# A change to a kernel

A Trainium2 kernel in Tile. Each change is traced through the code before it is run; then its result is given, and at the end why.

## The inputs

From the reference program:

~~~python
D_MODEL = 1024
BATCH = 1
SEQ = 256
DEPTH = 1
MIX_WIDTH = D_MODEL
MLA_WIDTH = MIX_WIDTH // 2
RET_WIDTH = MIX_WIDTH - MLA_WIDTH
MLA_HEADS = 4
MLA_NOPE_DIM = 128
MLA_ROPE_DIM = 64
MLA_QK_DIM = MLA_NOPE_DIM + MLA_ROPE_DIM
MLA_V_DIM = MLA_WIDTH // MLA_HEADS
MLA_Q_RANK = 256
MLA_KV_RANK = 128
Q_BLOCK = 128
RET_HEADS = 4
RET_HEAD_DIM = RET_WIDTH // RET_HEADS
RET_CHUNK = 128
MEM_TOKENS = 256
CROSS_HEADS = 4
CROSS_HEAD_DIM = D_MODEL // CROSS_HEADS
N_GROUPS = 4
EXPERTS_PER_GROUP = 8
N_EXPERTS = N_GROUPS * EXPERTS_PER_GROUP
TOP_K = 2
EXPERT_FF = 256
ROPE_BASE = 10000.0
EPS = 1e-6
NEG_INF = -1e30
IN_SPLITS = (MLA_Q_RANK, MLA_KV_RANK, MLA_ROPE_DIM, RET_WIDTH, RET_WIDTH, RET_WIDTH, RET_WIDTH)
IN_COLS = sum(IN_SPLITS)
DEPTH_2 = 2
HEAD_DIM = 64
FOX_HEADS = 8
FOX_WIDTH = FOX_HEADS * HEAD_DIM
POOL_GROUPS = 4
POOL_WINDOWS = (2, 4, 8, 16)
POOL_WIDTH = D_MODEL - FOX_WIDTH
POOL_GROUP_DIM = POOL_WIDTH // POOL_GROUPS
RWKV_HEADS = D_MODEL // HEAD_DIM
def setup_inputs(seed=0):
    out = dict(first_inputs(seed))
    for name, value in second_inputs(seed + 1).items():
        if name != "x":
            out[name + "_2"] = value
    return out
def setup_inputs(seed=0):
    import zlib
    import numpy as np
    out = dict(_drawn_inputs(seed))
    spreads = {}
    factors = {'mla_q_norm_g': 7.082,
     'mla_kv_norm_g': 8.0,
     'mla_q_qk_g': 8.0,
     'mla_k_qk_g': 8.0,
     'ret_gn_g': 13.815,
     'cross_norm_g': 8.0,
     'mem_norm_g': 4.01,
     'cross_q_qk_g': 4.271,
     'cross_k_qk_g': 4.673,
     'hy_f_bias_2': 21.808,
     'hy_q_gain_2': 118.944,
     'hy_k_gain_2': 123.4,
     'rw_k_k_2': 200.0,
     'rw_ln_b_2': 200.0,
     'moe_norm_g': 8.0,
     'router_b_group': 8.0,
     'router_b_expert': 8.0,
     'ffn_norm_2': 3.246,
     'hy_pool_scale_2': 33.063,
     'rw_w0_2': 3.654,
     'rw_w1_2': 8.0,
     'rw_w2_2': 8.0,
     'rw_a0_2': 2.776,
     'rw_a1_2': 3.354,
     'rw_a2_2': 3.321,
     'rw_k_a_2': 20.662,
     'rw_r_k_2': 2.979,
     'rw_ln_w_2': 44.842}
    for name, (base, spread) in spreads.items():
        noise = np.random.default_rng([zlib.crc32(name.encode()), seed]).standard_normal(out[name].shape)
        drawn = base * np.exp(spread * noise) if base else spread * noise
        out[name] = __import__('jax').numpy.asarray(drawn.astype(out[name].dtype))
    for name, factor in factors.items():
        out[name] = (out[name] * factor).astype(out[name].dtype)
    return out
~~~

## The kernel

This version passes the check below. Parts that the changes do not touch are left out, as marked.

~~~python
import math
from contextlib import ExitStack
from itertools import chain
import numpy as np
import concourse.bass as bass
import concourse.tile as tile
from concourse import mybir
F32 = mybir.dt.float32
F32R = mybir.dt.float32r
I32 = mybir.dt.int32
AF = mybir.ActivationFunctionType
ALU = mybir.AluOpType
AX = mybir.AxisListType
PSUM = bass.MemoryType.PSUM
P = 128
# ... lines 16 to 22 left out
def make_consts():
# ... lines 24 to 37 left out
    c["incl"] = np.concatenate([(i[:, None] <= i[None, :]), np.ones((P, P))], axis=1).astype(f32)
    c["sel8"] = np.repeat(np.eye(8), P, axis=1).astype(f32)
    pool = []
    tt = np.arange(T)
# ... lines 42 to 58 left out
    c["sel"] = np.stack([i < 64, i >= 64], axis=1).astype(f32)
# ... lines 60 to 74 left out
ROWS = {
# ... lines 76 to 78 left out
    "rowD": ("hy_q_gain_2", "hy_k_gain_2", "hy_f_bias_2"),
    "rowF": ("rw_ln_w_2", "rw_ln_b_2"),
}
def pack(inp):
    r = {"cols": np.concatenate([np.asarray(inp[n]).reshape(-1, P).T for n, _ in COLS], axis=1)}
# ... lines 84 to 111 left out
class Norm:
    def __init__(self, b, x, gain, pool=None, tag="f"):
        self.b, self.x, self.gain = b, x, gain
        self.f = Feat(b, 8, tag, b.nf, pool)
        self.ss = b.small.tile([P, 2, 2], F32, name=b.nm("nss"))
    def half(self, c):
        b = self.b
        for i in range(2 * c, 2 * c + 2):
# ... lines 120 to 123 left out
            for k in range(2):
# ... lines 125 to 127 left out
                ins = b.nc.scalar.activation(f1, src, AF.Copy, scale=g)
                b.stt(f2, src, g, f1.bitcast(F32), ALU.mult, ALU.subtract)
        self.last = ins.ins
        with b.tc.issue_after(self.last):
            for t in range(2):
                b.act(b.junk()[:, :512], self.x[t][:, c * 512 : c * 512 + 512], AF.Square, accum_out=self.ss[:, t, c : c + 1])
    def factors(self):
        b = self.b
        s = b.t([P, 2], "ssn", 2)
        b.tt(s, self.ss[:, :, 0], self.ss[:, :, 1], ALU.add)
        r = b.rstd(s, 1.0 / D, EPS, b.small.tile([P, 2], F32, name=b.nm("rx")))
        return [r[:, t : t + 1] for t in range(2)]
    def head_eps(self):
        b = self.b
        s = b.t([P, 2], "ssn", 2)
        b.tt(s, self.ss[:, :, 0], self.ss[:, :, 1], ALU.add)
        e = b.small.tile([P, 2], F32, name=b.nm("he"))
        b.ts(e, s, EPS / D, EPS * EPS, ALU.mult, ALU.add)
        return [e[:, t : t + 1] for t in range(2)]
class Block:
    def __init__(self, ctx, tc, I, C, out, dbg=None, phases="ABCDEFG"):
        self.ctx, self.tc, self.nc, self.I, self.C, self.out = ctx, tc, tc.nc, I, C, out
# ... lines 150 to 154 left out
        self.small = e(tc.tile_pool(name="small", bufs=1))
# ... lines 156 to 163 left out
        if "A" in phases or "B" in phases:
            with tc.tile_pool(name="pM", bufs=1, reuse_waits="tile") as self.pm:
# ... lines 166 to 170 left out
                if "B" in phases:
                    if "C" in phases:
# ... lines 173 to 180 left out
        if "C" in phases:
# ... lines 182 to 214 left out
    def nm(self, s="t"):
        self.n += 1
        return f"{s}_{self.n}"
    def t(self, shape, tag, bufs=1, dt=F32):
        pool = self.small if shape[-1] * (shape[1] if len(shape) > 2 else 1) <= 32 else self.side or self.pp
        return pool.tile(list(shape), dt, tag=tag, bufs=bufs, name=self.nm(tag))
    def s2(self, n, p=P):
        return self.pp.tile([P, 512], F32, tag="s2", bufs=self.n2, name=self.nm("s2"))[:p, :n]
    def s4(self, n, p=P):
        return self.pp.tile([P, 1024], F32, tag="s4", bufs=self.n4, name=self.nm("s4"))[:p, :n]
# ... lines 225 to 227 left out
        return self.pb.tile([P, 512], F32, tag="ps", name=self.nm("ps"))[:p, :w]
# ... lines 229 to 243 left out
    def act(self, out, in_, func=AF.Copy, **kw):
        self.nc.scalar.activation(out, in_, func, **kw)
    def tt(self, out, a, b, op):
        self.nc.vector.tensor_tensor(out, a, b, op)
    def stt(self, out, a, s, b, op0=ALU.mult, op1=ALU.mult):
        self.nc.vector.scalar_tensor_tensor(out, a, s, b, op0, op1)
    def ts(self, out, a, s1, s2=None, op0=ALU.mult, op1=None):
        if op1 is None:
            self.nc.vector.tensor_scalar(out, a, s1, None, op0)
        else:
            self.nc.vector.tensor_scalar(out, a, s1, s2, op0, op1)
    def rstd(self, ssq, scale, eps, r=None):
        n = ssq.shape[1]
        v = self.t([P, 16], "rs_v", 4)[:, :n]
        self.ts(v, ssq, scale, eps, ALU.mult, ALU.add)
# ... lines 259 to 272 left out
    def split_to(self, a, b, src):
        self.nc.scalar.copy(a, src)
        self.tt(b, src, a.bitcast(F32), ALU.subtract)
    def vec_b(self, ap, n, tag="vb", bufs=1):
        v = self.pp.tile([P, n], F32, tag=tag, bufs=bufs, name=self.nm(tag))
        self.nc.gpsimd.dma_start(v, ap.partition_broadcast(P))
        return v
# ... lines 280 to 298 left out
    def lin_tm_g(self, f, w, c0, ncol, nk, evac, ts=(0, 1)):
        ps = {t: self.psa(ncol) for t in ts}
        step = min(nk, CW // ncol)
        for k0 in range(0, nk, step):
            kk = min(step, nk - k0)
            w12 = self.wsplit(self.wchunk(w, k0, kk, c0, ncol))
            for k in range(kk):
                for t in ts:
# ... lines 307 to 313 left out
            if k0 + step >= nk:
                for late in [evac(t, ps[t]) for t in ts]:
# ... lines 316 to 318 left out
    def lin_tm(self, *a):
        for _ in self.lin_tm_g(*a):
# ... lines 321 to 323 left out
    def fill(self, n):
        for _ in range(n):
            if next(self.fill_it, self) is self:
# ... lines 327 to 332 left out
    def consts(self):
        nc = self.nc
        base = self.cp.tile([P, 352], F32, name="base")
        nc.scalar.dma_start(base, self.C["base"])
# ... lines 337 to 354 left out
    def to_fm(self, src, nk, f, t, k0=0):
        for b in range(0, nk, 4):
# ... lines 357 to 360 left out
            pv = ps.rearrange("p (k c) -> p k c", k=m)
            self.split_to(*f.blk(k0 + b, m, t * P, (t + 1) * P), pv)
    def new_f(self, nk=8, tag="f", bufs=None):
        return Feat(self, nk, tag, bufs or self.nf)
    def norm_diag(self, x):
        out = []
        for t in range(2):
            ss = self.t([P, 1], "ss", 4)
            self.act(self.junk(), x[t], AF.Square, accum_out=ss)
            r = self.rstd(ss, 1.0 / D, EPS)
            dg = self.t([P, P], "diag", 2)
            self.ts(dg, self.ident, r)
# ... lines 373 to 379 left out
    def spread(self, rs):
        ps = self.psb(T)
        for t in range(2):
            dg = self.t([P, P], "diag", 2)
            self.nc.gpsimd.tensor_tensor(dg, self.ident, rs[t].broadcast_to([P, P]), ALU.mult)
# ... lines 385 to 388 left out
    def ssq_heads(self, src, H, W):
        ss = self.t([P, 16], "ssh", 4)[:, :H]
        if H == 2:
            for h in range(2):
                self.act(self.junk()[:, :W], src[:, h, :], AF.Square, accum_out=ss[:, h : h + 1])
            return ss
        sq = self.s2(512).rearrange("p (h w) -> p h w", h=H)
        self.act(sq, src, AF.Square)
        self.nc.vector.tensor_reduce(ss, sq, AX.X, ALU.add)
        return ss
    def rope_tables(self, rx):
# ... lines 400 to 407 left out
        for t in range(2):
            self.ts(ang[:, t, :], inv, posf[:, t : t + 1])
        kk = self.s2(2 * n).rearrange("p (t n) -> p t n", t=2)
        self.ts(kk, ang, 1.0 / (2 * math.pi))
        magic = 12582912.0
        self.ts(kk, kk, magic, op0=ALU.add)
        self.ts(kk, kk, magic, op0=ALU.subtract)
# ... lines 415 to 420 left out
        self.ts(ang, ang, lim, -lim, ALU.min, ALU.max)
# ... lines 422 to 426 left out
        self.ts(cos, cos, -2.0, 1.0, ALU.mult, ALU.add)
        for tab in (sin, cos):
            for t in range(2):
                nc.gpsimd.tensor_tensor(tab[:, t, 32:], tab[:, t, 32:], rx[t].broadcast_to([P, 64]), ALU.mult)
        self.sin, self.cos = sin, cos
    def rope(self, out, x, t, half, H, off):
        c = self.cos[:, t, off : off + half].unsqueeze(1).broadcast_to([P, H, half])
        s = self.sin[:, t, off : off + half].unsqueeze(1).broadcast_to([P, H, half])
# ... lines 435 to 443 left out
    def softmax(self, ps, n, H, scale, diag=None):
        if diag is None:
            src = ps
        else:
# ... lines 448 to 450 left out
            cb = self.k["causal"].unsqueeze(1).broadcast_to([P, H, P])
# ... lines 452 to 456 left out
        self.ts(nm, mx, -scale)
        p = self.s2(H * n).rearrange("p (h n) -> p h n", h=H)
        sm = self.t([P, 8], "sm", 4)[:, :H]
        for h in range(H):
            self.act(p[:, h, :], src[:, h, :], AF.Exp, bias=nm[:, h : h + 1], scale=scale, accum_out=sm[:, h : h + 1])
        rc = self.t([P, 8], "rc", 4)[:, :H]
        self.nc.vector.reciprocal(rc, sm)
        for h in range(H):
            self.ts(p[:, h, :], p[:, h, :], rc[:, h : h + 1])
        return p
    def phase_a(self, x, with_memory):
        nc, I = self.nc, self.I
        rows = self.vec_b(I["rowA"], 1280, "rowA")
        gq, gkv, gqq, gkk, gg = (rows[:, a:b] for a, b in ((0, 256), (256, 384), (384, 576), (576, 768), (768, 1280)))
        f, rx, _ = self.norm_fm([x[:, 0, :], x[:, 1, :]], self.col["attn_norm_g"])
        self.rope_tables(rx)
        dm = self.t([P, 1024], "retd", 1)
        nc.gpsimd.dma_start(dm, self.C["ret"])
        W = I["w_in"][0]
# ... lines 476 to 479 left out
        for t in range(2):
            ss = self.t([P, 2], "ss", 4)
            sq = self.junk()
            self.act(sq[:, :256], cb[:, t, :256], AF.Square, accum_out=ss[:, 0:1], scale=1.0 / 16)
            self.act(sq[:, 256:384], cb[:, t, 256:384], AF.Square, accum_out=ss[:, 1:2], scale=128.0 ** -0.5)
            r = self.rstd(ss, 1.0, EPS)
            cn = self.t([P, 384], "cn", 2)
            self.stt(cn[:, :256], cb[:, t, :256], r[:, 0:1], gq)
# ... lines 488 to 525 left out
    def junk(self):
        return self.s2(512).bitcast(mybir.dt.bfloat16)
    def lin_res(self, f, w, x, after=None, ts=(0, 1)):
# ... lines 529 to 533 left out
        for c in range(2):
            self.lin_tm(f, w, 512 * c, 512, 8, res(c), ts)
# ... lines 536 to 538 left out
    def mla(self, cb, fc, gq, gk):
        nc, I = self.nc, self.I
# ... lines 541 to 547 left out
        for t in range(2):
            pe = cb[:, t, 384:448]
            sp = self.t([P, 1], "ss", 4)
            self.act(self.junk()[:, :64], pe, AF.Square, accum_out=sp)
            pg = self.t([P, 64], "pg", 2)
            self.tt(pg, pe, gk[:, 128:], ALU.mult)
            pr = self.t([P, 1, 64], "prp", 2)
            self.rope(pr, pg.unsqueeze(1), t, 32, 1, 0)
# ... lines 556 to 569 left out
        def q_evac(h0):
            def go(t, ps):
                qv = ps.rearrange("p (h w) -> p h w", h=2)
                rq = self.rstd(self.ssq_heads(qv, 2, 192), 1.0 / 192, EPS)
                def late():
                    qn = self.t([P, 384], "hn", 4).rearrange("p (h w) -> p h w", h=2)
                    for h in range(2):
                        self.stt(qn[:, h, :], qv[:, h, :], rq[:, h : h + 1], gq)
# ... lines 578 to 583 left out
        def kv_evac(h0):
            def go(t, ps):
# ... lines 586 to 589 left out
                self.ts(ssk2, ssk, sps[t], op0=ALU.add)
                rk = self.rstd(ssk2, 1.0 / 192, EPS)
                def late():
                    kn = self.t([P, 384], "hn", 4)[:, :256].rearrange("p (h w) -> p h w", h=2)
                    for h in range(2):
                        self.stt(kn[:, h, :], kvv[:, h, :P], rk[:, h : h + 1], gk[:, :P])
                    kr = self.t([P, 128], "hr", 4).rearrange("p (h w) -> p h w", h=2)
                    for h in range(2):
                        self.ts(kr[:, h, :], prs[t][:, 0, :], rk[:, h : h + 1])
# ... lines 599 to 616 left out
        def scores(t, h0):
            n = P * (t + 1)
            pv = self.psb(2 * n).rearrange("p (h n) -> p h n", h=2)
            qs = slice(t * P, (t + 1) * P)
            for j in range(2):
                h = h0 + 2 * j
                r = slice(h % 2 * 64, h % 2 * 64 + 64)
                self.mm(pv[:, j, :], qTn[:, h, qs], kTn[:, h, :n], True, False)
                self.mm(pv[:, j, :], qTr[r, h // 2, qs], kTr[r, h // 2, :n], False, True)
            return self.softmax(pv, n, 2, scale, t * P)
# ... lines 627 to 645 left out
    def units(self, scores, turn, us, n, after=None):
# ... lines 647 to 669 left out
        ps = self.psb(512)
# ... lines 671 to 690 left out
    def head_norm(self, dst, gain, c, todo, he):
        def go(t, ps):
            pv = ps.rearrange("p (h w) -> p h w", h=2)
            r = self.rstd(self.ssq_heads(pv, 2, 256), 1.0 / 256, he()[t])
            def late():
                n = self.t([P, 512], "rr", 4)
                for h in range(2):
                    self.stt(n[:, h * 256 : (h + 1) * 256], pv[:, h, :], r[:, h : h + 1], gain)
# ... lines 699 to 708 left out
    def memory(self):
        nc, I = self.nc, self.I
        m = self.pm.tile([P, 2, D], F32, name="mem")
        nc.gpsimd.dma_start(m, I["mem"][0].rearrange("(t p) d -> p t d", p=P))
        rows = self.pm.tile([P, 512], F32, name="rowB")
        nc.gpsimd.dma_start(rows, I["rowB"].partition_broadcast(P))
        gk, self.gcq = rows[:, :256], rows[:, 256:]
        self.ckT = self.pm.tile([P, 8, T], F32, name="ckT")
        self.cv = m
        W = I["cross_w_kv"][0]
        todo = []
        box = {}
        class Lazy:
            def k(_, *a):
# ... lines 723 to 727 left out
        key = lambda c: self.lin_tm_g(f, W, 512 * c, 512, 8, self.head_norm(self.ckT, gk, c, todo, lambda: box["e"]))
        return [self.do(norm), key(0), key(1), self.do(self.turn_heads, todo), val(0), val(1)]
    def phase_b(self, x):
        nc, I = self.nc, self.I
        self.fillers(*self.rest)
        self.fill(2)
        f, _, he = self.norm_fm([x[:, 0, :], x[:, 1, :]], self.col["cross_norm_g"], self.po, "o")
# ... lines 735 to 743 left out
        def scores(t, h0):
            qs = slice(t * P, (t + 1) * P)
            pv = self.psb(512).rearrange("p (h n) -> p h n", h=2)
            for j in range(2):
                for k in range(2):
                    self.mm(pv[:, j, :], qT[:, 2 * (h0 + j) + k, qs], self.ckT[:, 2 * (h0 + j) + k, :], k == 0, k == 1)
            return self.softmax(pv, T, 2, 256.0 ** -0.5)
# ... lines 751 to 762 left out
            for h in (2 * i, 2 * i + 1):
                po = self.psb(512)
                for d in range(2):
                    for k in range(2):
                        self.mm(po[:, d * T : (d + 1) * T], self.cv[:, k, (2 * h + d) * P : (2 * h + d + 1) * P], pT[k][:, h, :], k == 0, k == 1)
                self.split_to(*o.blk(2 * h, 2), po.rearrange("p (h c) -> p h c", h=2))
        self.units(scores, turn, [(0, 0), (1, 0), (0, 2), (1, 2)], 2, after)
        return o
    def cross_out(self, o, x, after=None):
        self.lin_res(o, self.I["cross_w_o"][0], x, after)
        self.sp = None
        self.dump("xB", x)
    we, ring, ahead = {}, (), 18
    def open_experts(self):
        self.pw_ = self.right("pW")
        self.we, self.ahead = {}, 0
        self.ring = [self.pw_.__enter__()] * 18
        self.load_experts(10)
    def load_experts(self, n):
        for i in range(self.ahead, min(self.ahead + n, 192)):
            pool = self.ring[i % (31 + NPC)]
            if pool is self.wp:
                w = pool.tile([P, CW], F32, tag="w", bufs=NRAW, name=self.nm("we"))
            else:
                w = pool.tile([P, CW], F32, tag="we", bufs=self.ring.count(pool), name=self.nm("we"))
            self.nc.sync.dma_start(w, self.I["experts"][i])
            self.we[i] = w.rearrange("p (e c) -> p e c", e=2)
        self.ahead += n
    def phase_c(self, x, o):
        nc, I = self.nc, self.I
        self.n2 = 5
        self.ring += [self.pp] * NPC
        ones = self.ones
        strict, iota = (self.pp.tile([P, n], F32, name="c_" + k) for k, n in (("strict", P), ("iota", 68)))
        wr = self.pp.tile([P, 8, 36], F32, name="wr")
        nc.gpsimd.dma_start(wr, I["router"].rearrange("(k p) c -> p k c", p=P))
        bb = self.vec_b(I["rowC"], 36, "rowC")
        for tl, k in ((strict, "strict"), (iota, "iota")):
            nc.gpsimd.dma_start(tl, self.C[k])
        gain = self.col["moe_norm_g"]
        for k in range(8):
            self.ts(wr[:, k, :], wr[:, k, :], gain[:, k : k + 1])
        xT = [self.t([P, 8, P], "xs", 2) for t in range(2)]
        ss = self.t([P, 2, 2], "ssC")
        pl = self.psb(72).rearrange("p (t e) -> p t e", t=2)
# ... lines 808 to 815 stand in the diff
                pv = ps.rearrange("p (k c) -> p k c", k=4)
# ... lines 817 to 825 stand in the diff
            self.ring += [self.pp] * 8
        else:
            with self.right("pS") as self.sp:
                self.cross_out(o, x, half)
                self.load_experts(NPC)
            self.po_.__exit__(None, None, None)
            p3 = self.right("pX")
            self.ring += [p3.__enter__()] * 8
        self.ring += [self.wp] * 5
        self.load_experts(31 + NPC - self.ahead)
        s2 = self.t([P, 2], "ssD")
        self.tt(s2, ss[:, :, 0], ss[:, :, 1], ALU.add)
        r = self.rstd(s2, 1.0 / D, EPS, self.small.tile([P, 2], F32, name="rC"))
        lg = self.pp.tile([P, 2, 36], F32, name="lg")
        self.tt(lg, pl, r.unsqueeze(2).broadcast_to([P, 2, 36]), ALU.mult)
        route = self.route(lg, bb, iota)
        A = next(route)
        pp = self.psb(64).rearrange("p (t e) -> p t e", t=2)
        self.mm(pp[:, 0, :], strict, A[:, 0, :], True, True)
        self.mm(pp[:, 1, :], strict, A[:, 1, :], True, False)
        self.mm(pp[:, 1, :], ones, A[:, 0, :], False, True)
        pos = self.pp.tile([P, 2, 32], F32, name="pos")
        self.ts(pos, A, -1e6, 1e6, ALU.mult, ALU.add)
        self.tt(pos, pos, pp, ALU.add)
        def slots(g):
            m = self.t([P, 2, 4, 32], "Pm", 2)
# ... lines 852 to 868 stand in the diff
                cnt = self.psb(32)
                with self.tc.issue_after(last.ins):
                    for t in range(2):
                        self.mm(cnt, ones, A[:, t, :], t == 0, t == 1)
                mx = self.pp.tile([P, 1], F32, name="mxc")
                nc.vector.tensor_reduce(mx, cnt, AX.X, ALU.max)
                mxi = self.pp.tile([P, 1], I32, name="mxi")
                nc.vector.tensor_copy(mxi, mx)
                most = nc.values_load(mxi[0:1, 0:1], min_val=0, max_val=T)
                with self.tc.If(most > 32):
                    self.overflow(x, r, gain, over, acc)
            es = slice(4 * g, 4 * g + 4)
            PG = self.t([P, 2, 4, 32], "PG", 2)
            for t in range(2):
                self.tt(PG[:, t], Pm[:, t], Gi[:, t, es].unsqueeze(2).broadcast_to([P, 4, 32]), ALU.mult)
            xs = self.t([P, 8, P], "xs", 2)
            for b in range(2):
                ps = self.psb(512)
                for j in range(4):
                    k = 4 * b + j
# ... lines 889 to 895 stand in the diff
                self.tr(ps[:, t * P : (t + 1) * P], PG[:, t].rearrange("p e s -> p (e s)"))
            nc.vector.tensor_copy(pT, ps)
            gu = self.psb(512)
            for k in range(8):
                w = self.expert(24 * g + 2 * k)
                for j in range(4):
                    self.mm(gu[32 * j : 32 * j + 32, :], xs[:, k, 32 * j : 32 * j + 32], w[j], k == 0, k == 7)
                self.load_experts(2)
            h = self.s2(512)
            self.act(h[:, :256], gu[:, :256], AF.Silu)
            self.tt(h[:, :256], h[:, :256], gu[:, 256:], ALU.mult)
            hT = self.t([P, 2, P], "hT", 2)
            ps = self.psb(256)
            for k in range(2):
                self.tr(ps[:, k * P : (k + 1) * P], h[:, k * P : (k + 1) * P])
            self.act(hT, ps.rearrange("p (k c) -> p k c", k=2))
            for n in range(2):
                py = self.psb(512)
                for k in range(2):
                    w = self.expert(24 * g + 16 + 4 * n + 2 * k)
                    for j in range(4):
                        self.mm(py[32 * j : 32 * j + 32, :], hT[:, k, 32 * j : 32 * j + 32], w[j], k == 0, k == 1)
                    self.load_experts(2)
                y = self.s2(512)
                self.act(y, py)
# ... lines 921 to 927 stand in the diff
                self.tt(x[:, t, sl], acc[2 * t + n], x[:, t, sl], ALU.add)
        if o is not None:
            p3.__exit__(None, None, None)
        return x
    def expert(self, i):
        w = [self.we.pop(i), self.we.pop(i + 1)]
        return [w[j // 2][:, j % 2, :] for j in range(4)]
    def overflow(self, x, r, gain, over, acc):
        nc = self.nc
        W = self.I["experts"].rearrange("(g n h) p c -> g n h p c", n=12, h=2)
        ov = over.rearrange("p t (g e) -> p t g e", e=4)
        hT = [self.t([P, 8, P], "xs", 2) for _ in range(2)]
        for t in range(2):
            dg = self.t([P, T], "pgT", 2)[:, :P]
            self.ts(dg, self.ident, r[:, t : t + 1])
            for b in range(2):
                ps = self.psb(512)
                for j in range(4):
                    self.mm(ps[:, j * P : (j + 1) * P], x[:, t, (4 * b + j) * P : (4 * b + j + 1) * P], dg, True, True)
                gb = gain[:, 4 * b : 4 * b + 4].unsqueeze(2).broadcast_to([P, 4, P])
                self.tt(hT[t][:, 4 * b : 4 * b + 4, :], ps.rearrange("p (k c) -> p k c", k=4), gb, ALU.mult)
        with self.tc.For_i(0, 8) as g:
            gd = bass.ds(g, 1)
            for e in range(4):
                col = self.t([P, 2], "ocol")
                for t in range(2):
                    nc.vector.tensor_copy(col[:, t : t + 1], ov[:, t, gd, e])
                h = self.s2(512).rearrange("p (b c) -> p b c", b=2)
                for b in range(2):
                    c0 = e % 2 * 512 + b * P
                    pg, pu = self.psb(T), self.psb(T)
                    for u, ps in enumerate((pg, pu)):
                        for k0 in (0, 4):
                            w = self.s2(512).rearrange("p (k f) -> p k f", k=4)
                            nc.sync.dma_start(w, W[gd, k0 : k0 + 4, e // 2, :, c0 + 256 * u : c0 + 256 * u + P].rearrange("g n p f -> p (g n) f"))
                            for t in range(2):
                                for k in range(4):
                                    self.mm(ps[:, t * P : (t + 1) * P], w[:, k, :], hT[t][:, k0 + k, :], k0 + k == 0 and t == 0, k0 + k == 7)
                    self.act(h[:, b, :], pg, AF.Silu)
                    self.tt(h[:, b, :], h[:, b, :], pu, ALU.mult)
                for n in range(2):
                    c0 = e % 2 * 512
                    ps = [self.psb(512) for _ in range(2)]
                    for b in range(2):
                        dn = self.s2(512)
# ... lines 973 to 975 left out
                    for t in range(2):
                        y = self.s2(512)
                        self.ts(y, ps[t], col[:, t : t + 1])
                        self.mm(acc[2 * t + n], self.ident, y, False, False)
    def route(self, lg, bb, iota):
# ... lines 981 to 983 left out
        b2 = lambda ap, n: ap.unsqueeze(2).broadcast_to([P, 2, n])
        by4 = lambda ap: ap.rearrange("p t (g e) -> p t g e", g=4)
        of4 = lambda ap: ap.unsqueeze(3).broadcast_to([P, 2, 4, 8])
        def first_max(v, n, off, nm_):
# ... lines 988 to 990 left out
            self.tt(oh, oh, iota[:, off : off + n].unsqueeze(1).broadcast_to([P, 2, n]), ALU.mult)
# ... lines 992 to 994 left out
        def softmax(v, n, nm_):
# ... lines 996 to 1000 left out
            nc.vector.reciprocal(sm, sm)
# ... lines 1002 to 1005 left out
        self.tt(gbi, gl, bb[:, :4].unsqueeze(1).broadcast_to([P, 2, 4]), ALU.add)
        gs = first_max(gbi, 4, 32, "gm")
        out = tl("gout", 2, 4)
        self.ts(out, gs, -NEG, NEG, ALU.mult, ALU.add)
        lm, sb = tl("lm", 2, 32), tl("sb", 2, 32)
        self.tt(by4(lm), by4(el), of4(out), ALU.add)
        self.tt(sb, lm, bb[:, 4:].unsqueeze(1).broadcast_to([P, 2, 32]), ALU.add)
        o1 = first_max(sb, 32, 36, "t1")
        self.stt(sb, o1, 2 * NEG, sb, ALU.mult, ALU.add)
        o2 = first_max(sb, 32, 36, "t2")
        A, G = tl("A", 2, 32), tl("G", 2, 32)
        self.tt(A, o1, o2, ALU.add)
        yield A
        gp = softmax(gl, 4, "gp")
        self.tt(gp, gp, gs, ALU.mult)
        gw = tl("gw", 2)
        red(gw, gp, AX.X, ALU.add)
        p = softmax(lm, 32, "ep")
        self.tt(G, p, A, ALU.mult)
        sm = tl("lws", 2)
        red(sm, G, AX.X, ALU.add)
        nc.vector.reciprocal(sm, sm)
        self.tt(sm, sm, gw, ALU.mult)
        self.tt(G, G, b2(sm, 32), ALU.mult)
        yield G
    def lin_fm_g(self, f, w, c0, ncol, nk, evac):
        for j in range(0, ncol, 256):
            ps = self.psa(512)
            for k0 in range(0, nk, 4):
                kk = min(4, nk - k0)
                w12 = self.wsplit(self.wchunk(w, k0, kk, c0 + j, 256))
                self.fm_acc(ps, w12, f, k0, kk, nk)
                if k0 + 4 >= nk:
                    evac(j // 256, ps)
                yield
    def lin_fm(self, *a):
        for _ in self.lin_fm_g(*a):
            pass
    def fm_acc(self, ps, w12, f, k0, kk, nk):
        for k in range(kk):
            for b in range(2):
                self.mm3(
                    ps[:, b * T : (b + 1) * T],
                    [w[:, b * P : (b + 1) * P] for w in w12[k]],
                    f.k(k0 + k),
                    k0 + k == 0 and b == 0,
                    k0 + k == nk - 1,
                )
    def phase_d(self, x, with_ffn):
        nc, I = self.nc, self.I
# ... lines 1056 to 1075 stand in the diff
        kT = self.t([P, 4, T], "kT", 1)
        todo = []
        def head_evac(dst, g):
            def go(t, ps):
                pv = ps.rearrange("p (h w) -> p h w", h=8)
                r = self.rstd(self.ssq_heads(pv, 8, 64), 1.0 / 64, he[t])
                def late():
                    n = self.t([P, 512], "hn", 4)
                    nv = n.rearrange("p (h w) -> p h w", h=8)
                    self.tt(nv, pv, r.unsqueeze(2).broadcast_to([P, 8, 64]), ALU.mult)
                    self.tt(nv, nv, g.unsqueeze(1).broadcast_to([P, 8, 64]), ALU.mult)
                    todo.append((dst, n, t, 0))
# ... lines 1088 to 1093 stand in the diff
        self.act(e, e, AF.Ln, bias=1.0)
        self.stt(lf, z, 0.0, e, ALU.min, ALU.subtract)
        pc = self.psb(T, 8)
        self.mm(pc, lf[:, 0, :], incl, True, False)
        self.mm(pc[:, P:], lf[:, 1, :], incl[:, :P], False, True)
        nct = self.t([8, T], "nct", 1)
        self.ts(nct, pc, -1.0)
        v = self.t([P, 2, 512], "v", 1)
        u = self.t([P, 2, 512], "u", 1)
        sg = self.t([P, 4, T], "sg", 1)
        o = self.new_f()
        pT = [self.t([P, 8, T], "pT0", 1), self.t([P, 8, P], "pT1", 1)]
        def pools():
            for g in range(0, 4, 2):
                pp = self.psb(512)
                for j in range(2):
                    us = [u[:, k, (g + j) * P : (g + j + 1) * P] for k in range(2)]
                    self.mm(pp[:, j * T : (j + 1) * T], us[0], band[:, g + j, :T], True, False)
                    self.mm(pp[:, j * T + P : (j + 1) * T], us[1], band[:, g + j, T:], False, True)
                pl = self.s2(512)
                self.act(pl, pp)
                pm = self.psb(512)
                for j in range(2):
                    self.mm(pm[:, j * T : (j + 1) * T], pw[:, g + j, :], pl[:, j * T : (j + 1) * T], True, True)
                for j in range(2):
                    src = pm[:, j * T : (j + 1) * T]
                    s = psc[:, g + j : g + j + 1]
                    o1, o2 = o.k(4 + g + j)
                    self.act(o1, src, AF.Copy, scale=s)
                    self.stt(o2, src, s, o1.bitcast(F32), ALU.mult, ALU.subtract)
                yield
        def sg_evac(j, ps):
            s = sg[:, 2 * j : 2 * j + 2, :]
            self.tt(s, ps.rearrange("p (b c) -> p b c", b=2), rb.unsqueeze(1).broadcast_to([P, 2, T]), ALU.mult)
        def scores(t, h0, par):
            n, H = P * (t + 1), 4 // (t + 1)
            qs = slice(t * P, (t + 1) * P)
            pv = self.psb(H * n).rearrange("p (h n) -> p h n", h=H)
            r = slice(64 * par, 64 * par + 64)
            for j in range(H):
                h = h0 + 2 * j + par
                self.mm(pv[:, j, :], qT[r, h // 2, qs], kT[r, h // 2, :n], True, False)
                self.mm(pv[:, j, :], sel[:, h * P : (h + 1) * P], nct[:, :n], False, True)
            return self.softmax(pv, n, H, 1.0, t * P)
        def turn(p, t, h0, par):
            H = 4 // (t + 1)
            hs = slice(h0 + par, h0 + 2 * H, 2)
            for kt in range(t + 1):
                pq = self.psb(H * P)
                for j in range(H):
                    self.tr(pq[:, j * P : (j + 1) * P], p[:, j, kt * P : (kt + 1) * P])
                src = pq.rearrange("p (h c) -> p h c", h=H)
                if kt == 0:
                    self.act(pT[0][:, hs, t * P : (t + 1) * P], src)
                else:
                    nc.vector.tensor_copy(pT[1][:, hs, :], src)
        self.fillers(
            self.lin_tm_g(f, W, 1024, 512, 8, lambda t, ps: self.act(v[:, t, :], ps, scale=rx[t])),
            self.lin_fm_g(f, W, 1536, 512, 8, sg_evac),
            self.lin_tm_g(f, W, 2056, 512, 8, lambda t, ps: self.act(u[:, t, :], ps, scale=rx[t])),
            pools(),
# ... lines 1155 to 1160 stand in the diff
        self.units(scores, turn, [(0, 0, 0), (0, 0, 1), (1, 0, 0), (1, 0, 1), (1, 4, 0), (1, 4, 1)], 3)
        self.fill(100)
        self.act(sg, sg, AF.Sigmoid)
        for h0 in range(0, 8, 4):
            po = self.psb(512)
            for h in range(h0, h0 + 4):
                r = slice(h % 2 * 64, h % 2 * 64 + 64)
                c = (h - h0) // 2 * T
                self.mm(po[r, c : c + T], v[:, 0, h * 64 : (h + 1) * 64], pT[0][:, h, :], True, False)
                self.mm(po[r, c + P : c + T], v[:, 1, h * 64 : (h + 1) * 64], pT[1][:, h, :], False, True)
            b = h0 // 2
            z = self.s2(512).rearrange("p (b c) -> p b c", b=2)
            self.tt(z, po.rearrange("p (b c) -> p b c", b=2), sg[:, b : b + 2, :], ALU.mult)
            self.split_to(*o.blk(b, 2), z)
        side.__exit__(None, None, None)
        self.side = None
        return self.lin_res(o, I["hy_w_out"][0], x, self.open_ffn(x, 0) if with_ffn else None)
    def phase_f(self, x, with_ffn):
        nc = self.nc
        I = {k[3:-2]: v[0] for k, v in self.I.items() if k.startswith("rw_")}
        self.n2, self.nf, self.nw, self.sw = 7, 3, 3, 512
        side_ = self.right("pFs")
        side = side_.__enter__()
        c_ = {}
        for n in ("cum", "gmask", "sel"):
            c_[n] = side.tile(list(self.C[n].shape), F32, name="c_" + n)
            nc.gpsimd.dma_start(c_[n], self.C[n])
        k8 = lambda slot, w=2048: (self.pp if slot in (0, 6) else side).tile([P, 2080], F32, tag=f"k8{slot}", bufs=1, name=self.nm("k8"))[:, :w]
        tm = lambda slot: k8(slot).rearrange("p (t d) -> p t d", t=2)
        k4 = lambda n, tag="k4", bufs=8: side.tile([P, D], F32, tag=tag, bufs=bufs, name=self.nm(n))
        k32 = lambda n: k4(n).rearrange("p (a b) -> p a b", a=32)
        fmt = lambda slot: k8(slot).rearrange("p (i c t) -> p i c t", i=8, c=4)
        sg, kkF = tm(1), fmt(5)
        mu = self.col["rw_mu_2"]
        a0c, kkc, kac, rkc = (self.col[f"rw_{n}_2"] for n in ("a0", "k_k", "k_a", "r_k"))
        hF = k8(0).rearrange("p (k c) -> p k c", k=8)
        dF = k8(6).rearrange("p (k c) -> p k c", k=8)
        dg = self.norm_diag([x[:, 0, :], x[:, 1, :]])
        for b in range(4):
            ps = self.psb(512)
            for k in range(2):
                for t in range(2):
                    self.mm(ps[:, k * T + t * P : k * T + (t + 1) * P], x[:, t, (2 * b + k) * P : (2 * b + k + 1) * P], dg[t], True, True)
            for k in range(2):
                self.act(hF[:, 2 * b + k, :], ps[:, k * T : (k + 1) * T], AF.Copy, scale=self.col["mix_norm_2"][:, 8 + 2 * b + k : 9 + 2 * b + k])
            s = slice(2 * b, 2 * b + 2)
            self.tt(dF[:, s, 1:], hF[:, s, : T - 1], hF[:, s, 1:], ALU.subtract)
            self.ts(dF[:, s, 0:1], hF[:, s, 0:1], -1.0)
# ... lines 1209 to 1217 left out
        def rows(ap, n, extra=None):
# ... lines 1219 to 1221 left out
            if extra is not None:
                nc.sync.dma_start(r[n : n + 1], extra.unsqueeze(0))
# ... lines 1224 to 1264 left out
        ws = rows(I["w2"], 64, I["w0"])
# ... lines 1266 to 1270 left out
        ws = rows(I["a2"], 64)
# ... lines 1272 to 1281 left out
        for t in range(2):
            for i in range(0, 8, 2):
# ... lines 1284 to 1286 left out
                pv = pc.rearrange("p (b c j) -> p b c j", b=2, c=2)
                for d, sc in ((ep, 1.0), (em, -1.0)):
                    self.act(d[:, i : i + 2, 2 * t : 2 * t + 2, :], pv, AF.Exp, scale=sc)
# ... lines 1290 to 1295 left out
        arx = lambda x_, sl: ar[:, sl, :, x_, :].rearrange("p i c t -> p (i c) t")
        for j in range(4):
            sl = slice(2 * j, 2 * j + 2)
            self.tt(arx(1, sl), arx(1, sl), fl(ep[:, sl, :, 1:65]), ALU.mult)
        v0 = k4("v0")
        UV = [None, None, k4("UV", "uv", 2), k4("UV", "uv", 2)]
# ... lines 1302 to 1317 left out
        sel = c_["sel"]
        bon = side.tile([P, 2, 16], F32, name="bon")
        def head_sums(src):
            ps = self.psb(8).rearrange("p (t h) -> p t h", t=2)
            for t in range(2):
                for b in range(2):
                    self.mm(ps[:, t, 2 * b : 2 * b + 2], src[:, b * T + t * P : b * T + (t + 1) * P], sel, True, True)
            return ps
        def k_evac(j, ps):
            sl = slice(2 * j, 2 * j + 2)
            sq, am, bo = self.s2(512), self.s2(512), self.s2(512)
            for b in range(2):
                i = 2 * j + b
                bs = slice(b * T, (b + 1) * T)
                self.act(sq[:, bs], ps[:, bs], AF.Square, scale=kkc[:, i : i + 1])
                self.act(kkF[:, i].rearrange("p c t -> p (c t)"), ps[:, bs], AF.Copy, scale=kkc[:, i : i + 1])
                self.ts(am[:, bs], av[:, i].rearrange("p c t -> p (c t)"), -1.0, kac[:, i : i + 1], ALU.add, ALU.mult)
            nr = self.t([P, 2, 4], "nr", 2)
            self.ts(nr, head_sums(sq), 1e-24, op0=ALU.max)
            nc.vector.reciprocal(nr, nr)
            nx = self.s2(512).rearrange("p (t h w) -> p t h w", t=2, h=4)
            self.act(nx, nr.unsqueeze(3).broadcast_to([P, 2, 4, 64]), AF.Sqrt)
# ... lines 1340 to 1343 left out
            kk = fl(kkF[:, sl])
            self.tt(kk, kk, p3(pn), ALU.mult)
            self.stt(arx(0, sl), kk, -1.0, fl(ep[:, sl, :, 0:64]), ALU.mult, ALU.mult)
            self.tt(kk, kk, fl(av[:, sl]), ALU.mult)
            self.tt(kk, kk, fl(em[:, sl, :, 1:65]), ALU.mult)
            self.stt(am, am, 1.0, ps, ALU.add, ALU.mult)
            self.tt(fl(kT[:, sl]), p3(am), fl(em[:, sl, :, 1:65]), ALU.mult)
# ... lines 1351 to 1356 left out
        gt = [self.wp.tile([P, CW], F32, tag="w", bufs=NRAW, name=self.nm("gt")) for _ in range(2)]
# ... lines 1358 to 1361 left out
        gss = [rows(I["g2"][b * P : b * P + n, :], n) for b, n in ((0, P), (1, 32))]
# ... lines 1363 to 1393 left out
        for s in range(31):
            n, m = 31 - s, s + 1
            pr = self.s2(n * m).rearrange("p (a b) -> p a b", a=n)
            self.tt(pr, Ll[:, m:, s : s + 1].broadcast_to([P, n, m]), Xl[:, s : s + 1, 0:m].broadcast_to([P, n, m]), ALU.mult)
            self.tt(Xl[:, m:, 0:m], Xl[:, m:, 0:m], pr, ALU.add)
        G = [k8(s).rearrange("p (h x) -> p h x", h=16) for s in (2, 3, 4, 0)]
        for c in range(4):
            nc.gpsimd.memset(G[c][Us(c % 2), :, 0:64], 0.0)
        def products(c):
            q = c % 2
            parts = (Ks(q), slice(0, 64)), (slice(0, P), slice(64, P))
            for hh in range(2):
                rh = slice(64 * hh, 64 * hh + 64)
                for i0 in (0, 4):
# ... lines 1408 to 1411 left out
                    for r, cs_ in parts:
                        self.act(G[c][r, 2 * i0 + hh : 2 * i0 + hh + 7 : 2, cs_], ps[r, :, cs_])
                    yield
            for r, cs_ in parts:
                m = gm[r, P * q + cs_.start : P * q + cs_.stop].unsqueeze(1)
                nc.gpsimd.tensor_tensor(G[c][r, :, cs_], G[c][r, :, cs_], m.broadcast_to([m.shape[0], 16, 64]), ALU.mult)
# ... lines 1418 to 1433 left out
        with self.tc.issue_after(last.ins):
# ... lines 1435 to 1438 left out
        X = [self.pp.tile([P, D], F32R, tag="f1", bufs=self.nf, name=self.nm("X")).bitcast(F32).rearrange("p (n t) -> p n t", n=16) for _ in range(2)]
# ... lines 1440 to 1454 left out
        gb = [[self.s2(512) for _ in range(2)] for _ in range(2)]
        pool = nc.gpsimd.tensor_tensor
        h8 = lambda ap: ap.rearrange("p (h c) -> p h c", h=8)
        for p in range(2):
            for hb in range(2):
                for q in range(2):
                    bq = bon[Ks(q), p, 8 * hb : 8 * hb + 8].unsqueeze(2).broadcast_to([64, 8, 64])
                    pool(h8(gb[p][hb][Ks(q)]), h8(UV[2 * p + q][Ks(q), hb * 512 : hb * 512 + 512]), bq, ALU.mult)
        for hb in range(2):
            sl = slice(hb * 512, (hb + 1) * 512)
            ln = [self.s2(512) for _ in range(2)]
            for n in range(2):
                nc.gpsimd.dma_start(ln[n], self.I["rowF"][n * D + hb * 512 : n * D + hb * 512 + 512].partition_broadcast(P))
            for p in range(2):
                pool(gb[p][hb], gb[p][hb], ln[1], ALU.add)
                pool(gb[p][hb], gb[p][hb], gt[p][:, sl], ALU.mult)
                pool(gt[p][:, sl], ln[0], gt[p][:, sl], ALU.mult)
# ... lines 1472 to 1474 left out
        Ss = [k4("S").rearrange("p (i v) -> p i v", i=8) for _ in range(3)]
# ... lines 1476 to 1484 left out
        for p in range(2):
            ys = [self.psa(512) for _ in range(2)]
            yss.append(ys)
            for q in range(2):
# ... lines 1489 to 1494 left out
                for hb in range(2):
                    pr = self.psb(512)
                    for h in heads[hb]:
                        self.mm(pr[Us(q), cs(h)], G[c][:, h, 0:64], UV[c][:, hs_(h)], h == 8 * hb, c == 0)
# ... lines 1499 to 1503 left out
                for hb in range(2):
# ... lines 1505 to 1507 left out
                    ins = nc.vector.tensor_copy(UV[c][Us(q), half[hb]], pu[Us(q)])
                    if c == 2:
                        after = ins.ins
                if todo:
                    outputs(*todo.pop(0))
                for hb in range(2 if c < 3 else 0):
# ... lines 1514 to 1518 left out
                    pv = pS.rearrange("p (i v) -> p i v", i=4)
                    if c:
                        self.tt(Sc[hb], pv, Sc[hb], ALU.add)
                        pv = Sc[hb]
                    self.tt(Sc[hb], pv, Dc[:, i4, c].unsqueeze(2).broadcast_to([P, 4, 64]), ALU.mult)
                    self.act(Ss[c][0:64, i4, 0:64], Sc[hb][0:64])
                    nc.vector.tensor_copy(Ss[c][64:128, i4, 64:128], Sc[hb][64:128])
                def outputs(c, q, ys, S, hb):
                    y = ys[hb][Ks(q)]
                    for h in heads[hb]:
                        self.mm(y[:, cs(h)], G[c][:, h, 64:128], UV[c][:, hs_(h)], h == 8 * hb, c == 0)
# ... lines 1530 to 1537 left out
        for p in range(2):
            for hb in range(2):
                with self.tc.issue_after(after):
# ... lines 1541 to 1543 left out
                tt(z, z, gb[p][hb], ALU.add)
                self.to_fm(z, 4, o, p, 4 * hb)
            with self.tc.issue_after(inverse.ins):
                self.lin_res(o, I["w_o"], x, go if p else None, ts=(p,))
# ... lines 1548 to 1551 left out
        pp = self.ffn_pool.__enter__()
# ... lines 1553 to 1567 left out
    def ffn(self, x, l):
        nc, I = self.nc, self.I
        self.pp, self.side, self.n2, self.nf, self.nw, self.sw = self.ffn_set
# ... lines 1571 to 1574 left out
        acc = [self.psa(512) for _ in range(4)]
        n = F // 256
        for c in range(n):
# ... lines 1578 to 1582 left out
            if c == 0:
                rb = self.spread(rx).unsqueeze(1).broadcast_to([P, 2, T])
# ... lines 1585 to 1601 left out
        for t in range(2):
            for m in range(2):
                sl = slice(m * 512, (m + 1) * 512)
                self.stt(x[:, t, sl], acc[2 * t + m], rx[t], x[:, t, sl], ALU.mult, ALU.add)
        return x
    def group_norm(self, ps, H, W, eps, engines=2, root=False):
# ... lines 1608 to 1614 left out
        if root:
            r = self.t([P, 8], "gr", 4)[:, :H]
            self.ts(r, mv[:, :, 1], eps, op0=ALU.add)
            nc.vector.reciprocal(r, r)
# ... lines 1619 to 1624 left out
        for h in range(H):
            sl = slice(h * W, (h + 1) * W)
            if h % engines:
                self.ts(y[:, sl], ps[:, sl], r[:, h : h + 1], nb[:, h : h + 1], ALU.mult, ALU.add)
            else:
                self.act(y[:, sl], ps[:, sl], AF.Identity, scale=r[:, h : h + 1], bias=nb[:, h : h + 1])
# ... lines 1631 to 1634 left out
router experts cols rowA rowB rowC rowD rowF""".split()
def kernel(**inputs):
# ... lines 1637 to 1639 left out
    arrays, I, C = {}, {}, {}
    inputs = {k: np.asarray(v) for k, v in inputs.items()}
    inputs.update(pack(inputs))
    for name in _INS:
        a = np.ascontiguousarray(inputs[name])
        arrays[f"in_{name}_dram"] = a
        I[name] = nc.dram_tensor(f"in_{name}_dram", a.shape, mybir.dt.from_np(a.dtype), kind="ExternalInput").ap()
    for name, a in make_consts().items():
        arrays[f"c_{name}_dram"] = a
        C[name] = nc.dram_tensor(f"c_{name}_dram", a.shape, mybir.dt.from_np(a.dtype), kind="ExternalInput").ap()
    out = nc.dram_tensor("out_0_dram", (1, T, D), F32, kind="ExternalOutput").ap()
    with tile.TileContext(nc, schedule_with_timeline_sim=True) as tc:
        with ExitStack() as ctx:
            Block(ctx, tc, I, C, out)
    r = run_bass_kernel_spmd(nc, [arrays], core_ids=[0])
    return r.results[0]["out_0_dram"]
~~~

## The check

Each version is built for the chip and then run in the instruction-level simulator with its race detector on. The run must end, and the outputs must be finite and agree with the reference within bounds. A version can fail by a data race, a semaphore race, a deadlock, NaN or inf, wrong values, a read of memory that it has not written, or a refusal by the build. The simulator fills memory that was never written with NaN and refuses most reads of bytes that still belong to an earlier tile. Tile gives a tile its slot at its first write; tiles of one tag take their slots in the order in which the code first writes them, while other ready work may be reordered; a deadlock over slots is found when the kernel is built.

## Change 1, to the kernel above

~~~diff
--- before.py
+++ after.py
@@ -808,8 +808,6 @@
         def half(c):
             sl = slice(c * 512, c * 512 + 512)
             for t in range(2):
-                self.act(self.junk()[:, :512], x[:, t, sl], AF.Square, accum_out=ss[:, t, c : c + 1])
-            for t in range(2):
                 ps = self.psb(512)
                 for j in range(4):
                     self.tr(ps[:, j * P : (j + 1) * P], x[:, t, (4 * c + j) * P : (4 * c + j + 1) * P])
@@ -817,9 +815,12 @@
                 if t:
                     nc.vector.tensor_copy(xT[t][:, 4 * c : 4 * c + 4, :], pv)
                 else:
-                    self.act(xT[t][:, 4 * c : 4 * c + 4, :], pv)
+                    ins = nc.scalar.copy(xT[t][:, 4 * c : 4 * c + 4, :], pv)
                 for k in range(4 * c, 4 * c + 4):
                     self.mm(pl[:, t, :], xT[t][:, k, :], wr[:, k, :], k == 0 and t == 0, k == 7)
+            with self.tc.issue_after(ins.ins):
+                for t in range(2):
+                    self.act(self.junk()[:, :512], x[:, t, sl], AF.Square, accum_out=ss[:, t, c : c + 1])
         if o is None:
             half(0)
             half(1)
@@ -852,17 +853,18 @@
             es = slice(4 * g, 4 * g + 4)
             for t in range(2):
                 self.tt(m[:, t], pos[:, t, es].unsqueeze(2).broadcast_to([P, 4, 32]), iota[:, :32].unsqueeze(1).broadcast_to([P, 4, 32]), ALU.is_equal)
-                self.ts(m[:, t], m[:, t], r[:, t : t + 1])
-            return m
-        Pm = slots(0)
-        G = next(route)
-        ri = self.t([P, 2], "ri", 1)
-        nc.vector.reciprocal(ri, r)
-        Gi = self.pp.tile([P, 2, 32], F32, name="Gi")
-        self.tt(Gi, G, ri.unsqueeze(2).broadcast_to([P, 2, 32]), ALU.mult)
-        over = self.pp.tile([P, 2, 32], F32, name="over")
-        self.ts(over, pp, 32.0, op0=ALU.is_ge)
-        self.tt(over, over, G, ALU.mult)
+                ins = nc.vector.tensor_scalar(m[:, t], m[:, t], r[:, t : t + 1], None, ALU.mult)
+            return m, ins.ins
+        Pm, ins = slots(0)
+        with self.tc.issue_after(ins):
+            G = next(route)
+            ri = self.t([P, 2], "ri", 1)
+            nc.vector.reciprocal(ri, r)
+            Gi = self.pp.tile([P, 2, 32], F32, name="Gi")
+            self.tt(Gi, G, ri.unsqueeze(2).broadcast_to([P, 2, 32]), ALU.mult)
+            over = self.pp.tile([P, 2, 32], F32, name="over")
+            self.ts(over, pp, 32.0, op0=ALU.is_ge)
+            self.tt(over, over, G, ALU.mult)
         acc = [self.psa(512) for _ in range(4)]
         for g in range(8):
             if g == 4:
@@ -889,7 +891,7 @@
                     for t in range(2):
                         self.mm(ps[:, j * P : (j + 1) * P], x[:, t, k * P : (k + 1) * P], Pm[:, t].rearrange("p e s -> p (e s)"), t == 0, t == 1)
                 gb = gain[:, 4 * b : 4 * b + 4].unsqueeze(2).broadcast_to([P, 4, P])
-                self.tt(xs[:, 4 * b : 4 * b + 4, :], ps.rearrange("p (k c) -> p k c", k=4), gb, ALU.mult)
+                got = nc.vector.tensor_tensor(xs[:, 4 * b : 4 * b + 4, :], ps.rearrange("p (k c) -> p k c", k=4), gb, ALU.mult)
             pT = self.t([P, T], "pgT", 2)
             ps = self.psb(T)
             for t in range(2):
@@ -921,7 +923,8 @@
                 for t in range(2):
                     last = self.mm(acc[2 * t + n], pT[:, t * P : (t + 1) * P], y, g == 0, g == 7)
             if g < 7:
-                Pm = slots(g + 1)
+                with self.tc.issue_after(got.ins):
+                    Pm, _ = slots(g + 1)
         for n in range(2):
             for t in range(2):
                 sl = slice(n * 512, (n + 1) * 512)
@@ -1056,20 +1059,13 @@
         I = {k[:-2]: v for k, v in I.items() if k.endswith("_2")}
         side = self.right("pDs")
         self.side = side.__enter__()
-        gq = self.vec_b(I["hy_q_gain"][0], 64, "gq", 1)
-        gk = self.vec_b(I["hy_k_gain"][0], 64, "gk", 1)
-        fb = self.vec_b(I["hy_f_bias"][0], 8, "fb", 1)
+        rows = self.t([P, 136], "rowD", 1)
+        gq, gk, fb = (rows[:, a:b] for a, b in ((0, 64), (64, 128), (128, 136)))
         sel = self.t([8, 8 * P], "sel8", 1)
-        nc.gpsimd.dma_start(sel, self.C["sel8"])
         incl = self.t([P, T], "incl", 1)
-        nc.gpsimd.dma_start(incl, self.C["incl"])
         band = self.t([P, 4, 384], "band", 1)
-        nc.gpsimd.dma_start(band, self.C["pool"].rearrange("p (g c) -> p g c", g=4))
         pw = self.t([P, 4, P], "pw", 1)
-        nc.gpsimd.dma_start(pw, I["hy_pool_w"][0].rearrange("g c d -> c g d"))
         psc = self.t([P, 4], "psc", 1)
-        nc.gpsimd.dma_start(psc, I["hy_pool_scale"][0].rearrange("(g p) -> p g", p=P), allow_slow_non_contiguous=True)
-        self.ts(gq, gq, 0.125)
         f, rx, he = self.norm_fm([x[:, 0, :], x[:, 1, :]], self.col["mix_norm_2"][:, :8])
         W = I["hy_w_in"][0]
         qT = self.t([P, 4, T], "qT", 1)
@@ -1088,6 +1084,8 @@
                 return late
             return go
         lf, z, e = (self.t([P, 2, 8], n, 1) for n in ("lf", "fz", "fe"))
+        nc.sync.dma_start(rows, self.I["rowD"].partition_broadcast(P))
+        self.ts(gq, gq, 0.125)
         self.lin_tm(f, W, 2048, 8, 8, lambda t, ps: self.stt(z[:, t, :], ps, rx[t], fb, ALU.mult, ALU.add))
         self.act(e, z, AF.Abs)
         self.act(e, e, AF.Exp, scale=-1.0)
@@ -1155,6 +1153,11 @@
         )
         self.lin_tm(f, W, 0, 512, 8, head_evac(qT, gq))
         self.lin_tm(f, W, 512, 512, 8, head_evac(kT, gk))
+        nc.sync.dma_start(sel, self.C["sel8"])
+        nc.sync.dma_start(incl, self.C["incl"])
+        nc.sync.dma_start(band, self.C["pool"].rearrange("p (g c) -> p g c", g=4))
+        nc.sync.dma_start(pw, I["hy_pool_w"][0].rearrange("g c d -> c g d"))
+        nc.sync.dma_start(psc, I["hy_pool_scale"][0].rearrange("(g p) -> p g", p=P), allow_slow_non_contiguous=True)
         rb = self.spread(rx)
         self.fill(2)
         self.turn_heads(todo)
~~~

### Trace

1. The hunks, in order.
 - Hunk 1 (`half(c)`, first part): the two Square activations into `junk()` (tag `s2`) with `accum_out=ss[:, t, c : c + 1]` leave the head of the function.
 - Hunk 2 (`half(c)`, second part): the t=0 evacuation into `xT[0]` becomes `nc.scalar.copy` and is kept as `ins`; the Squares return under `issue_after(ins.ins)`.
 - Hunk 3 (`slots`): the scaling of `m[:, t]` (tag `Pm`, 2 buffers) becomes a direct `tensor_scalar`, and the function returns a pair. `G`, `ri`, `Gi`, `over` are traced under `issue_after(ins)`.
 - Hunk 4: the write of `xs` becomes a direct `tensor_tensor` kept as `got`.
 - Hunk 5: `slots(g + 1)` is traced under `issue_after(got.ins)`.
 - Hunk 6 (`phase_d`): three row vectors become slices of one tile `rows` [128, 136]; the loads of `sel`, `incl`, `band`, `pw`, `psc` and the 0.125 scaling leave.
 - Hunk 7: `rows` is loaded on the sync queue and `gq` scaled, just before the `z` projection.
 - Hunk 8: the five constant loads return on the sync queue, after the q and k projections.

2. `half`, hunks 1 and 2. Within one call, t=0 runs four transposes of `x[:, 0, ...]` into `ps`, then `ins = nc.scalar.copy(xT[0][:, 4 * c : 4 * c + 4, :], pv)`; t=1 takes the `tensor_copy` branch and leaves `ins` bound. The `with` therefore always finds `ins` from t=0. For c=0 the Squares write `ss[:, 0, 0:1]` and `ss[:, 1, 0:1]`; for c=1 they write column 1. Together these are all four entries that `self.tt(s2, ss[:, :, 0], ss[:, :, 1], ALU.add)` reads.

 Could the forced order form a cycle? The copy waits for transposes of `x`; the Squares wait for the copy and for an `s2` slot. The copy uses no `s2` slot and no `ss`, so nothing it needs lies behind the Squares. Scalar reads of PSUM and float32 writes to SBUF are legal for that engine. This closes on the operand lists.

3. Could the moved Squares see a changed `x`? They read `x[:, t, sl]` in the same half-width slice the transposes read, and the next printed write of `x` in this phase is `self.tt(x[:, t, sl], acc[2 * t + n], ...)` after the expert loop. The read remains ahead of that write in code, so Tile carries the write-after-read dependence.

4. `slots`, hunk 3. For g=0, `es` is 0:4; t=0 and t=1 write `m[:, t]` with `is_equal`, then scale in place by `r[:, t : t + 1]`, a [128, 1] operand. The replaced helper issued exactly `tensor_scalar(out, a, s1, None, op0)` with multiply by default, so the arithmetic is unchanged. The caller unpacks `Pm, ins`.

 Inside the block, `next(route)` resumes after `yield A`, and `G` and the reciprocals on VectorE gain an edge to an earlier instruction. Does `slots(0)` need anything made in the block? It reads `pos`, `iota`, `r`; none is made there. No cycle.

5. Hunks 4 and 5. `got` is assigned on both b=0 and b=1, so after the inner loop it names the second `xs` write. At g=0, `slots(1)` takes the second `Pm` buffer; at g=3, `slots(4)` reuses the buffer of group 2, whose last readers are the matmuls that fill `ps` for `xs` of group 2, and the transposes use `PG`, not `Pm`. `got` of group g depends on the matmuls reading `Pm` of g, not on `slots(g + 1)`. At g=6, `slots(7)` is the last; `if g < 7` stops there. The unpacked `Pm, _` matches the new return. No cycle.

6. Hunk 6, the row tile. `self.t([P, 136], "rowD", 1)` is wider than 32, so it goes to `self.side`. `ROWS` has `"rowD": ("hy_q_gain_2", "hy_k_gain_2", "hy_f_bias_2")`, of 64, 64 and 8 values from `HEAD_DIM` and `FOX_HEADS`, which agrees with 0:64, 64:128, 128:136. `rowD` is in `_INS`, and the load uses `self.I`, not the filtered local `I`. The packing body is left out.

 Who reads the slices first? `fb` is read in the `z` evacuation and `gq`, `gk` in `head_evac`; both are called after hunk 7's `nc.sync.dma_start(rows, ...)` and `self.ts(gq, gq, 0.125)`. The scaling also follows the load. That closes the rows.

7. Hunk 8, `sel`. Its reader is `self.mm(pv[:, j, :], sel[:, h * P : (h + 1) * P], nct[:, :n], False, True)` in `scores`, run by `self.units(...)`, after the load. `band`, `pw` and `psc` are read in `pools()`, a generator body that runs only when a filler step reaches it; it is fourth in `self.fillers(...)`. The printed `self.fill(2)` comes after the loads, and no printed line advances the fillers between their registration and the loads; parts of `lin_tm_g` are left out. These three raise no finding from printed lines.

8. Hunk 8, `incl`. Who writes it before its first read? The tile is made by `incl = self.t([P, T], "incl", 1)`, which gives no bytes. Its old load stood directly below and is deleted. The order of straight-line code after the change is:
 - load of `rows`, scaling of `gq`, the `z` projection, `act(e, z, AF.Abs)`, Exp, Ln, and `self.stt(lf, z, 0.0, e, ...)`;
 - `pc = self.psb(T, 8)`, then `self.mm(pc, lf[:, 0, :], incl, True, False)` and `self.mm(pc[:, P:], lf[:, 1, :], incl[:, :P], False, True)`;
 - `self.ts(nct, pc, -1.0)`;
 - allocation of `v`, `u`, `sg`, definitions of `pools`, `scores`, `turn`, the call of `fillers`;
 - the q and k `lin_tm` calls;
 - only then `nc.sync.dma_start(incl, self.C["incl"])`.

 Are those two `mm` calls inside a deferred function? `go` and `late` end at `return late` and `return go`; the `lf, z, e` line is back at the method's own indentation, and so are the `pc` lines. They run at once.

9. Could the scheduler move the load ahead of the matmuls? Dependences follow the accesses in code order. The matmul is a read and the load a later write, so the pair is write-after-read: the load is held behind the matmuls. There is no earlier write of this `incl` for the read to depend on; `self.t` gives a new tile, and the printed code fills it nowhere else.

 Could another tile's contents serve? The tag `incl` is private with one buffer. Since a slot comes at the first write, the matmul at the read has a tile that owns no written bytes. This does not depend on timing: the first matmul of `pc` meets it on every schedule.

10. The consequence if the read were carried out: `pc` would take NaN through the matmul from all 128 rows of `incl`, then `nct`, the score bias and the softmax. That comes later than the read itself.

11. Weighing. The phase C reordering closes on acyclic edges, and the merged row tile is loaded before use. The one certain fault is `incl`, read as the moving operand of the first `pc` matmul while its only write stands dozens of lines below. It is the earliest fault in program order. The forecast is a failure at a read of memory never written, ahead of any NaN in the output.

Verdict before the run: it reads memory that it has not written, or goes out of bounds (chance of passing: 2 in 100).

### Result

The version read memory that it had not written, or went out of bounds.

~~~text
RuntimeError: Attempt to read data for sbuf tensor incl_1162_4524 (id: 990) accessed memory that's potentially conflicting with
  - we_1100_4219 (line 787, 
~~~

## Trying a fix

Steps 8 and 9 found this fault: `incl_1162_4524` (id 990) is that tile, read before its only load. The conflicting `we_1100_4219` was made at line 787, the `we` tile of `load_experts`, an earlier owner of those bytes; the message is cut there.

~~~diff
--- before.py
+++ after.py
@@ -1086,4 +1086,5 @@
         lf, z, e = (self.t([P, 2, 8], n, 1) for n in ("lf", "fz", "fe"))
         nc.sync.dma_start(rows, self.I["rowD"].partition_broadcast(P))
+        nc.sync.dma_start(incl, self.C["incl"])
         self.ts(gq, gq, 0.125)
         self.lin_tm(f, W, 2048, 8, 8, lambda t, ps: self.stt(z[:, t, :], ps, rx[t], fb, ALU.mult, ALU.add))
@@ -1155,5 +1156,4 @@
         self.lin_tm(f, W, 512, 512, 8, head_evac(kT, gk))
         nc.sync.dma_start(sel, self.C["sel8"])
-        nc.sync.dma_start(incl, self.C["incl"])
         nc.sync.dma_start(band, self.C["pool"].rearrange("p (g c) -> p g c", g=4))
         nc.sync.dma_start(pw, I["hy_pool_w"][0].rearrange("g c d -> c g d"))
~~~

The load of `incl` now stands in code before both `pc` matmuls, so they depend on it and the tile holds its slot first. It stays on the sync queue beside `rows`, with no new tile or space. `sel` is still loaded before `self.units`, and `band`, `pw`, `psc` before the printed `self.fill(2)`. The remaining risk is a left-out line that advances `pools()` sooner, or a slot wait met only when built. Chance of passing: 90 in 100.

The patched version passed the check.

The run confirms that with `incl` loaded ahead of both `pc` matmuls the version passes; it was not run on a chip. The patch cures the fault. It gives up one part of the change, the place of that load after the q and k projections, while keeping its move to the sync queue and past the call of `norm_fm`. The printed code shows no second place to mend, and the other hunks were tested only together.

## Why change 1 failed

The deciding rule comes from the check's description: a tile gets its slot at its first write, and most reads of bytes still belonging to an earlier tile are refused, here the matmul's read of `incl`. In the passing kernel the load of `incl` stood directly after its allocation, so a write preceded every read.

A chip would be harmed too, by the code's order: the matmuls would take whatever lay there, in place of the inclusive mask.

The trace in hindsight. The trace's verdict was right, and steps 8 and 9 decided it.

Step 10 is false on content for this run: it says `pc` "would take NaN through the matmul from all 128 rows of `incl`". The message shows bytes in conflict with an earlier tile, so at least part of what lay there was that tile's and not never-written NaN throughout. Step 11's "memory never written" has the same slip.

Step 6 left the packing body and step 7 parts of `lin_tm_g` unseen. The patched version's pass settles for this check that the other late loads, the merged `rows` and the `issue_after` edges do no harm together.

To carry over. When a change moves a tile's first write later, find every read that runs between the old and new places, in straight-line code and in any generator or closure body that is advanced or called there, and check that each byte read is still written first.
